# A change to a kernel

A Trainium2 kernel in raw Bass. Each change is traced through the code before it is run; then its result is given, and at the end why.

## The inputs

From the reference program:

~~~python
D_MODEL = 1024
BATCH = 1
SEQ = 1024
DEPTH = 1
CHUNK = 64
Q_BLOCK = 128
HEAD_DIM = 64
N_HEADS_FOX = 8
N_HEADS_DSA = 8
IDX_HEADS = 8
IDX_DIM = 64
TOPK_MAX = 256
ROPE_THETA = 10000.0
N_GROUPS = 4
EXPERTS_PER_GROUP = 8
N_EXPERTS = N_GROUPS * EXPERTS_PER_GROUP
TOP_K_INNER = 2
D_EXPERT = 512
EPS = 1e-6
W_FOX = N_HEADS_FOX * HEAD_DIM
W_DSA = N_HEADS_DSA * HEAD_DIM
IN_SPLITS = (W_FOX, W_FOX, W_FOX, N_HEADS_FOX,
             W_DSA, HEAD_DIM, HEAD_DIM,
             IDX_HEADS * IDX_DIM, IDX_DIM, IDX_HEADS,
             D_MODEL, D_MODEL)
IN_COLS = 3 * W_FOX + N_HEADS_FOX + W_DSA + 2 * HEAD_DIM + IDX_HEADS * IDX_DIM + IDX_DIM + IDX_HEADS + 2 * D_MODEL
N_ATTN_HEADS = 8
N_DELTA_HEADS = 8
ATTN_WIDTH = N_ATTN_HEADS * HEAD_DIM
DELTA_WIDTH = N_DELTA_HEADS * HEAD_DIM
MIX_WIDTH = ATTN_WIDTH + DELTA_WIDTH
DILATED_BRANCHES = ((128, 1), (512, 4), (2048, 16))
PAD_UNIT = 2048
N_BUCKETS = 32
MAX_DISTANCE = 2048
CONV_WIDTH = 4
NEG_INF = -1e30
def setup_inputs(seed=0):
    out = dict(first_inputs(seed))
    for name, value in second_inputs(seed + 1).items():
        if name != "x":
            out[name + "_2"] = value
    return out
def setup_inputs(seed=0):
    import zlib
    import numpy as np
    out = dict(_drawn_inputs(seed))
    spreads = {}
    factors = {'ada_b': 2.975,
     'norm1_g': 5.06,
     'norm2_g': 2.759,
     'b_gate': 8.0,
     'qn_fox': 8.0,
     'kn_fox': 8.0,
     'qn_dsa': 8.0,
     'kn_dsa': 8.0,
     'router_b_grp': 8.0,
     'router_b_exp': 8.0,
     'norm_attn_g_2': 4.325,
     'rel_bias_2': 3.257,
     'delta_norm_g_2': 8.0,
     'norm_ffn_g_2': 3.701}
    for name, (base, spread) in spreads.items():
        noise = np.random.default_rng([zlib.crc32(name.encode()), seed]).standard_normal(out[name].shape)
        drawn = base * np.exp(spread * noise) if base else spread * noise
        out[name] = __import__('jax').numpy.asarray(drawn.astype(out[name].dtype))
    for name, factor in factors.items():
        out[name] = (out[name] * factor).astype(out[name].dtype)
    return out
~~~

## The kernel

This version passes the check below. Parts that the changes do not touch are left out, as marked.

~~~python
from contextlib import ExitStack, contextmanager
import numpy as np
import concourse.bass as bass
from concourse import mybir
P = 128
S = 1024
D = 1024
NT = S // P
KD = D // P
H = 8
DH = 64
W = H * DH
CH = 512
EPS = 1e-6
NEG = -1e30
FIRST_CHUNKS = 2 * D // CH
C_FQ, C_FK, C_FV, C_FLOG = 0, W, 2 * W, 3 * W
# ... lines 18 to 22 left out
C_IW = C_IK + DH
C_GATE = C_IW + H
# ... lines 25 to 40 left out
        self.eng, self.sem, self.count, self.base = eng, sem, 0, 0
# ... lines 42 to 61 left out
    for sem in g.sems:
        nc.release_semaphore(sem)
    g.sems.clear()
def rows(dram):
    return dram.rearrange("(t p) n -> p t n", p=P)
def row_bcast(vec, n):
    return vec.rearrange("(a n) -> a n", a=1).broadcast_to([P, n])
def row_sums(nc, row, w, cT, c):
    for half in range(2):
# ... lines 71 to 77 left out
        last = nc.tensor.matmul(out[:, j:j + 1], row[:, j * P:(j + 1) * P], pick[:, :], start=True, stop=True)
    return last
def modulation(nc, g):
    NJ = 6 * D // P
    with stage(nc, g) as ctx:
        sb = lambda name, shape, dt=F32: ctx.enter_context(nc.sbuf_tensor(name, shape, dt))
        pb = lambda name, shape: ctx.enter_context(nc.psum_tensor(name, shape, F32))
        w = [sb(f"ada{n}", [P, KD, CH]) for n in range(FIRST_CHUNKS)]
        row = [sb(f"mod_row{b}", [P, CH]) for b in range(2)]
        vec_rows = sb("vec_rows", [6 * KD, P])
        bias_rows = [sb(f"bias_rows{b}", [NJ, P]) for b in range(2)]
        biasT, cT = g.biasT, g.cT
# ... lines 90 to 92 left out
        small = g.sem("mod_small")
# ... lines 94 to 96 left out
        summed, row_copied, turned = g.sem("mod_summed"), g.sem("mod_row_copied"), g.sem("mod_turned")
        picked = g.sem("mod_picked")
        smalls = [(g.ident[:, :], g.d["c_ident"]), (bias_rows[0][:, :], g.d["ada_b"][0].rearrange("(r p) -> r p", p=P)),
                  (bias_rows[1][:, :], g.d["b_ada_2"][0].rearrange("(r p) -> r p", p=P))]
# ... lines 101 to 138 left out
        def _(dve):
# ... lines 140 to 151 left out
    sb = lambda name, shape: ctx.enter_context(nc.sbuf_tensor(name, shape, F32))
# ... lines 153 to 155 left out
    def sem(name):
        g.sems.append(nc.alloc_semaphore(name))
        return g.sems[-1]
    g.sem = sem
# ... lines 160 to 162 left out
    g.biasT, g.cT = sb("biasT", [P, 96]), sb("cT", [P, 2 * KD])
# ... lines 164 to 166 left out
    g.chain = lambda eng: Chain(eng, g.sem(f"chain{nc.next_id()}"))
    return g
def sparse_columns(nc, g, x_dram, hT, dqT, dkT, iqT, ikT, dv, wi, scratch, space, aT):
    G = H + 1
    HF = DH // 2
    REST = 3 * DH + H
    with stage(nc, g) as ctx:
        sb = lambda n, shape, dt=F32: ctx.enter_context(nc.sbuf_tensor("sc_" + n, shape, dt))
        bank = [ctx.enter_context(nc.psum_tensor(f"sc_bank{b}", [P, CH], F32)) for b in range(8)]
# ... lines 176 to 184 left out
        sem = lambda n: g.sem("sc_" + n)
        x_loaded = [sem(f"x_loaded{b}") for b in range(2)]
        squared, scaled, x_flipped, normed, gained = (sem(n) for n in ("squared", "scaled", "x_flipped", "normed", "gained"))
        rest_loaded, dq_loaded, iq_loaded, small = sem("rest_loaded"), sem("dq_loaded"), sem("iq_loaded"), sem("small")
# ... lines 189 to 195 left out
        smalls = [(pos_i[:, :, :], g.d["positions"][0].rearrange("(t p u) -> p t u", p=P, u=1)), (inv[:, :], row_bcast(g.d["c_inv"], HF))]
# ... lines 197 to 201 left out
        def _(sp):
            def load_x(t):
                sp.dma_start(x[t % 2][:, :], rows(x_dram)[:, t, :]).then_inc(x_loaded[t % 2], 16)
# ... lines 205 to 215 left out
            w, w_vector = side_buffers(space, aT)
# ... lines 217 to 220 left out
        def _(pe):
# ... lines 222 to 228 left out
            def product(t, w, to, loaded, count, copied, done):
# ... lines 230 to 262 left out
        def _(act):
# ... lines 264 to 317 left out
        def _(dve):
# ... lines 319 to 385 left out
def side_work():
    columns = [C_FQ, C_FK, C_FV] + list(range(C_GATE, N1, CH))
    vectors = list(range(FIRST_CHUNKS * CH, 6 * D, CH))
    logs = [("log", 0, t) for t in range(NT)]
    tasks = []
# ... lines 391 to 393 left out
    tasks = logs + tasks
# ... lines 395 to 411 left out
def load_vector(nc, g, eng, w, n):
    c = side_work()[1][n]
    eng.dma_start(w, g.d["ada_w"][0].rearrange("(k p) n -> p k n", p=P)[:, :, c:c + CH]).then_inc(g.vector_loaded, 16)
def choose(nc, g, iqT, ikT, mask, hT, wi, space, aT):
    HALF = [slice(0, DH), slice(DH, P)]
    with stage(nc, g) as ctx:
        sb = lambda n, shape, dt=F32: ctx.enter_context(nc.sbuf_tensor("ch_" + n, shape, dt))
# ... lines 419 to 422 left out
        w, w_vector = side_buffers(space, aT)
        w_log = sb("w_log", [P, KD, H])
        OUTS = 4
        out = [sb(f"out{b}", [P, CH]) for b in range(OUTS)]
        side_ps = [ctx.enter_context(nc.psum_tensor(f"ch_side{b}", [P, CH], F32)) for b in range(2)]
        row = [sb(f"row{b}", [P, CH]) for b in range(2)]
# ... lines 429 to 431 left out
        rectified, used = g.sem("ch_rectified"), g.sem("ch_used")
# ... lines 433 to 448 stand in the diff
                if i in turn_behind and turn_behind[i] + 1 < len(vectors):
                    sp.wait_ge(weighed, 4 * (turn_behind[i] + 1))
                    load_vector(nc, g, sp, w_vector, turn_behind[i] + 1)
        @block.tensor
        def _(pe):
            def side(i, kind, n, t):
                if i >= 2:
                    pe.wait_ge(side_copied, i - 1)
                if kind == "log":
                    pe.wait_ge(log_loaded, 16)
                    by, width = w_log, H
                else:
                    pe.wait_ge(g.columns_loaded[n % 2], 16 * (n // 2 + 1))
                    by, width = w[n % 2], CH
# ... lines 463 to 465 left out
            def turn(k):
                pe.wait_ge(weighed, 4 * (k + 1))
                if k == 0:
                    pe.wait_ge(one_set, 1)
                row_columns(nc, mod_ps[:, 4 * k:4 * k + 4], row[k % 2], one).then_inc(turned, 1)
# ... lines 471 to 490 left out
        def _(act):
            def side(i, kind, n, t):
                act.wait_ge(side_done, i + 1)
                c, width = (C_FLOG, H) if kind == "log" else (columns[n], CH)
# ... lines 495 to 502 stand in the diff
                if u >= 2:
# ... lines 504 to 507 left out
                for kind, n, tile in shares[u]:
                    side(i, kind, n, tile)
                    i += 1
            for kind, n, tile in left:
                side(i, kind, n, tile)
                i += 1
            for b in range(OUTS):
# ... lines 515 to 533 stand in the diff
            def gather(t, p):
                u = (t - first) * (H // 2) + p
# ... lines 536 to 552 left out
            for t in range(first, NT):
                w = (t + 1) * P
                sc = score[t % 2][:, 0:w]
                dve.wait_ge(used, H * (t - first + 1))
# ... lines 557 to 563 left out
            dve.wait_ge(turned, len(vectors))
            cols = slice(FIRST_CHUNKS * CH // P, 6 * D // P)
            chain(nc.vector.tensor_tensor(g.modT[:, cols], mod_ps[:, 0:4 * len(vectors)], g.biasT[:, cols], ALU.add))
def attending(nc, g, dqT, dkT, dv, mask, space, dsa, aT):
    PAIRS = H // 2
    HALF = [slice(0, DH), slice(DH, P)]
    with stage(nc, g) as ctx:
        sb = lambda n, shape, dt=F32: ctx.enter_context(nc.sbuf_tensor("ad_" + n, shape, dt))
# ... lines 572 to 580 left out
        lf, tmp, before = (space[:, 13 * D + 3 * P + n * NT * H:13 * D + 3 * P + (n + 1) * NT * H].rearrange("p (t h) -> p t h", h=H) for n in range(3))
# ... lines 582 to 591 left out
        sem = lambda n: g.sem("ad_" + n)
        qk_loaded, v_loaded, lf_loaded, small = sem("qk_loaded"), sem("v_loaded"), sem("lf_loaded"), sem("small")
# ... lines 594 to 597 left out
        biased, logged, f_ready, cumulated, lined, ones_set = (sem(n) for n in ("biased", "logged", "f_ready", "cumulated", "lined", "ones_set"))
        scored, reduced, exped = [sem(f"scored{a}") for a in range(2)], sem("reduced"), sem("exped")
        flipped, copied = sem("flipped"), [sem(f"copied{b}") for b in range(2)]
        weighted, inverted, taken = sem("weighted"), sem("inverted"), sem("taken")
        units = [(fox, t, p) for fox in (False, True) for t in range(NT) for p in range(PAIRS)]
        U, DSA = len(units), NT * PAIRS
# ... lines 604 to 628 left out
        out_v = g.d["w_out"][0].rearrange("(k p) n -> p k n", p=P)
        smalls = [(tri[:, :], g.d["c_tri"]), (f_bias[:, :], row_bcast(g.d["b_fgt"][0], H)), (causal[:, :], g.d["c_causal"])]
# ... lines 631 to 633 left out
        def _(sp):
            def load_plain(t):
                if t >= 2:
                    sp.wait_ge(restored, PAIRS * (t - 1))
                sp.dma_start(plain[t % 2], g.d["decay_line"][:, t * P:(t + 1) * P].unsqueeze(0).broadcast_to([P, H, P])).then_inc(plain_loaded[t % 2], 16)
            sp.dma_start(lf[:, :, :], rows(g.d["proj1"])[:, :, C_FLOG:C_FLOG + H]).then_inc(lf_loaded, 16)
            for dst, src in smalls:
                sp.dma_start(dst, src).then_inc(small, 16)
            sp.dma_start(qk, rows(g.d["proj1"])[:, :, C_FQ:C_FQ + 2 * W]).then_inc(qk_loaded, 16)
            sp.dma_start(v, rows(g.d["proj1"])[:, :, C_FV:C_FV + W]).then_inc(v_loaded, 16)
            sp.wait_ge(line_stored, 16)
# ... lines 645 to 660 stand in the diff
            for t in range(NT):
# ... lines 662 to 665 left out
            for t in range(NT):
                nc.gpsimd.tensor_tensor(by_head(qk[:, t, :]), by_head(qk[:, t, :]), q_stat[:, t, :].unsqueeze(2).broadcast_to([P, 2 * H, DH]), ALU.mult).then_inc(normed, 1)
            def mask_block(t):
                pool.wait_ge(plain_loaded[t % 2], 16 * (t // 2 + 1))
                nc.gpsimd.tensor_tensor(decay[:, :, t * P:(t + 1) * P], plain[t % 2], causal[:, :].unsqueeze(1).broadcast_to([P, H, P]), ALU.add).then_inc(masked, 1)
            pool.wait_ge(small, 16 * len(smalls))
# ... lines 672 to 679 left out
        def _(pe):
# ... lines 681 to 774 left out
        def _(act):
# ... lines 776 to 822 left out
        def _(dve):
# ... lines 824 to 844 left out
            def result(T):
                fox, t, _ = units[T * PAIRS]
# ... lines 847 to 849 left out
                first = 0 if fox else PAIRS
# ... lines 851 to 856 left out
            for u in range(U):
# ... lines 858 to 869 left out
                if u == U_BIAS:
                    dve.wait_ge(lf_loaded, 16)
                    TT(lf[:, :, :], lf[:, :, :], f_bias[:, :].unsqueeze(1).broadcast_to([P, NT, H]), ALU.add).then_inc(biased, 1)
# ... lines 873 to 897 left out
                    dve.sem_inc(turned_copied[0], 1)
# ... lines 899 to 906 stand in the diff
        dkT, v, wi = sb("dkT", [P, S]), sb("v", [P, NT, DH]), sb("wi", [P, NT, H])
        dqT = dsa[:, 0:H // 2 * S].rearrange("p (h s) -> p h s", s=S)
        mask = dsa[:, H // 2 * S:H // 2 * S + mask_offset(NT)]
        with ExitStack() as inner:
            hT = space[:, 0:KD * S].rearrange("p (k s) -> p k s", s=S)
            iqT = space[:, KD * S:KD * S + H // 2 * S].rearrange("p (h s) -> p h s", s=S)
            ikT = inner.enter_context(nc.sbuf_tensor("at_ikT", [P, S], F32))
            sparse_columns(nc, g, x_dram, hT, dqT, dkT, iqT, ikT, v, wi, mask, space, aT)
            choose(nc, g, iqT, ikT, mask, hT, wi, space, aT)
        attending(nc, g, dqT, dkT, v, mask, space, dsa, aT)
NG, EG, NE, F = 4, 8, 32, 512
# ... lines 918 to 920 left out
def joining(nc, g, space, dsa, aT):
# ... lines 922 to 924 left out
    with stage(nc, g) as ctx:
        sb = lambda n, shape, dt=F32: ctx.enter_context(nc.sbuf_tensor("jn_" + n, shape, dt))
        bank = [ctx.enter_context(nc.psum_tensor(f"jn_bank{b}", [P, CH], F32)) for b in range(8)]
# ... lines 928 to 935 stand in the diff
        w = sb("w", [P, KD, R])
# ... lines 937 to 959 left out
        for t in range(NT):
            chunk_at["first", t] = len(chunk_at)
            if t % 2 == 1:
                chunk_at["second", t] = len(chunk_at)
        turns = {t: [n for (_, at), n in chunk_at.items() if at == t - 1 or (t == 2 and at == 0)] for t in range(2, NT + 2)}
        EARLY = NT - 2
        logit_bank = lambda t: bank[5] if t < EARLY else bank[2 + t - EARLY]
# ... lines 967 to 976 stand in the diff
        to_exp, from_exp = sem("to_exp"), sem("from_exp")
        onehot, counted, iota, ranked = sem("onehot"), sem("counted"), sem("iota"), sem("ranked")
        picked, owned, owners, placed, weighted, told, valued, tabled, owners_at, sorted_ = (sem(n) for n in ("picked", "owned", "owners", "placed", "weighted", "told", "valued", "tabled", "owners_at", "sorted"))
# ... lines 980 to 982 left out
        smalls = [(w[:, :, 0:NG], g.d["router_w_grp"][0].rearrange("(k p) n -> p k n", p=P)),
                  (w[:, :, NG:R], g.d["router_w_exp"][0].rearrange("(k p) n -> p k n", p=P)),
                  (bias[:, 0:NG], row_bcast(g.d["router_b_grp"][0], NG)), (bias[:, NG:R], row_bcast(g.d["router_b_exp"][0], NE)),
                  (pick[:, :], row_bcast(g.d["c_pick"], NE)), (tri[:, :], g.d["c_tri_strict"])]
        block = ctx.enter_context(nc.Block())
        @block.sync
        def _(sp):
            def load_gate(t):
# ... lines 991 to 1008 stand in the diff
                    sp.wait_ge(x_stored[t % 2], 16 * (t // 2))
                    load_x(t)
                load_mod(chunk_at["first", t] + 1)
                if t + 2 < NT:
                    sp.wait_ge(mixed, 2 * (t + 1))
                    load_gate(t + 2)
                if ("second", t) in chunk_at and t + 1 < NT:
                    load_mod(chunk_at["second", t] + 1)
            w13, w2 = expert_weights(space, aT)
            sp.wait_ge(product, 2 * NT)
            sp.dma_start(w2[0], g.d["exp_w2"][0, 0].rearrange("(k p) f -> p k f", p=P)).then_inc(g.w2_loaded[0], 16)
            sp.wait_ge(mixed, 2 * NT)
            sp.dma_start(w13[0][0], g.d["exp_w1"][0, 0].rearrange("(k p) f -> p k f", p=P)).then_inc(g.w1_loaded[0], 16)
            sp.wait_ge(weighed, KD * CHUNKS)
            sp.dma_start(w13[0][1], g.d["exp_w3"][0, 0].rearrange("(k p) f -> p k f", p=P)).then_inc(g.w3_loaded[0], 16)
        @block.tensor
        def _(pe):
            def merge(t, c):
                pe.wait_ge(proj_loaded[c], 32)
                if t >= 1:
                    pe.wait_ge(taken, 2 * (t - 1) + c + 1)
                for s in range(2):
                    for k in range(K):
                        last = nc.tensor.matmul(bank[2 * c + s][:, :], aT[:, s * K + k, t * P:(t + 1) * P], w_proj[:, s, k, cols(c)], start=k == 0, stop=k == K - 1)
                last.then_inc(product, 1)
            def flip_m(t):
                pe.wait_ge(mixed, 2 * t + 2)
                if t == 1:
                    pe.wait_ge(m_copied, 1)
                elif t >= 2:
                    pe.wait_ge(x_copied, t - 1)
                for k in range(KD):
# ... lines 1041 to 1047 stand in the diff
                    if c == 1:
                        pe.wait_ge(l_taken, min(t, EARLY))
# ... lines 1050 to 1056 stand in the diff
                if t + 1 < NT:
                    pe.wait_ge(m_copied, t + 2)
# ... lines 1059 to 1063 left out
            def logit(t):
                if t == 0:
                    pe.wait_ge(small, 16 * len(smalls))
                pe.wait_ge(x_copied, t + 1)
                pe.wait_ge(added, 2 * t + 2)
                if t >= EARLY:
                    pe.wait_ge(taken, 2 * NT)
                for n in turns[t + 2]:
                    pe.wait_ge(weighed, KD * (n + 1))
# ... lines 1073 to 1076 left out
            def count(n, to, tiles):
                flat = lambda a: a[:, tiles, :].rearrange("p a b -> p (a b)")
                pe.wait_ge(onehot, n + 1)
                pe.wait_ge(taken, 2 * NT)
                nc.tensor.matmul(to, tri[:, :], flat(t32), start=True, stop=False)
                return nc.tensor.matmul(to, ones[:, :], flat(ahead), start=False, stop=True)
            for k in range(KD):
# ... lines 1084 to 1101 stand in the diff
            logit(NT - 2)
            flip_x(NT - 1)
# ... lines 1104 to 1115 left out
            pe.wait_ge(weighted, 1)
            for i in range(2 * NT):
                last = nc.tensor.matmul(bank[4][:, 0:TABLE], picks[0][:, i, :], in_block[1][:, i, :], start=i == 0, stop=i == 2 * NT - 1)
            last.then_inc(valued, 1)
        @block.scalar
# ... lines 1121 to 1127 stand in the diff
                if t >= 2:
                    act.wait_ge(projected, 2 * (t - 1))
                for n in range(2):
                    last = nc.scalar.copy(mT[t % 2][:, 4 * n:4 * n + 4, :], by_tile(bank[6 + n]))
# ... lines 1132 to 1158 left out
            nc.scalar.activation(t4[:, :, :], t4[:, :, :], ACT.Exp)
# ... lines 1160 to 1171 stand in the diff
            nc.gpsimd.iota(place[:, :], [[0, 1]], base=0, channel_multiplier=1, **exact).then_inc(iota, 1)
            nc.gpsimd.iota(empty[:, :], [[0, 1]], base=SLOTS + 1, channel_multiplier=1, **exact).then_inc(iota, 1)
            nc.gpsimd.iota(code[:, :, :], [[4 * P, NT], [1, 2]], base=1, channel_multiplier=4, **exact).then_inc(iota, 1)
            nc.gpsimd.memset(g.entries[:, :, :], 0).then_inc(iota, 1)
            for t in range(NT + 2):
                if t >= 2:
                    pool.wait_ge(added, 2 * (t - 2) + 2)
# ... lines 1179 to 1186 stand in the diff
            pool.wait_ge(iota, 6)
            pool.wait_ge(product, 2 * NT)
            for n, tiles in enumerate((range(EARLY), range(EARLY, NT))):
# ... lines 1190 to 1199 left out
        def _(dve):
# ... lines 1201 to 1208 left out
            V.tensor_copy(gate1[:, CH:D], bank[5][:, :]).then_inc(gate_set, 1)
            def mix(t, c):
                dve.wait_ge(product, 2 * t + c + 1)
                dve.wait_ge(opened, t + 1)
# ... lines 1213 to 1216 left out
                TT(open_[1], open_[1], bank[2 * c + 1][:, :], ALU.mult).then_inc(taken, 1)
# ... lines 1218 to 1232 left out
            def weigh(at, t):
                if (at, t) in chunk_at:
                    n = chunk_at[at, t]
                    dve.wait_ge(mod_loaded, 16 * (n + 1))
                    if n >= ACCS:
                        dve.wait_ge(l_taken, min(t_ - 1 for t_, ns in turns.items() if n - ACCS in ns))
                    to = acc[n % ACCS][:, :]
                    TS(to, w_mod[:, 0, :], g.cT[:, KD:KD + 1], None, ALU.mult).then_inc(weighed, 1)
                    for k in range(1, KD):
                        dve.wait_ge(weighed, KD * n + k)
                        V.scalar_tensor_tensor(to, w_mod[:, k, :], g.cT[:, KD + k:KD + k + 1], to, ALU.mult, ALU.add).then_inc(weighed, 1)
# ... lines 1244 to 1284 left out
            for t in range(NT):
# ... lines 1286 to 1293 stand in the diff
                    residual(t - 1, 0)
                    weigh("second", t)
                    residual(t - 1, 1)
            early, late = slice(0, EARLY), slice(EARLY, NT)
            scale_rows(NT - 2)
            route(early)
            residual(NT - 1, 0)
            residual(NT - 1, 1)
# ... lines 1302 to 1314 left out
            chain(TT(both[:, :, :, :], o[:, :, :, :], start[:, :].unsqueeze(1).unsqueeze(1).broadcast_to([P, NT, 2, NE]), ALU.mult))
            chain(V.tensor_reduce(block_at[:, :, :], both[:, :, :, :], AX, ALU.add))
            chain(TT(block_at[:, :, :], block_at[:, :, :], turn[:, :, :], ALU.add))
            pairs = lambda a, half: a[:, half * NT // 2:(half + 1) * NT // 2, :].rearrange("p t j -> p (t j)").unsqueeze(2).broadcast_to([P, NT, TABLE])
            for half in range(2):
                TT(in_block[0][:, half * NT:(half + 1) * NT, :], blocks_iota[:, :].unsqueeze(1).broadcast_to([P, NT, TABLE]), pairs(block_at, half), ALU.is_equal).then_inc(placed, 1)
            TT(tmp[:, :], end[:, :], place[:, 0:1].broadcast_to([P, NE]), ALU.is_le).then_inc(owners_at, 1)
            dve.wait_ge(owners_at, 1)
            chain(V.tensor_reduce(owner[:, :], tmp[:, :], AX, ALU.add))
            TS(owner[:, :], owner[:, :], float(NE - 1), None, ALU.min).then_inc(owned, 1)
            dve.wait_ge(told, 1)
            dve.wait_ge(iota, 6)
            codes = bank[3][:, 0:TABLE]
            chain(TS(token_i[:, :], codes, 0.25, -0.375, ALU.mult, ALU.add))
            V.tensor_copy(g.entries[:, :, 0], token_i[:, :]).then_inc(tabled, 1)
            dve.wait_ge(owners, 1)
# ... lines 1331 to 1346 left out
            TT(in_block[1], in_block[0], weight[:, :, :].rearrange("p t j -> p (t j)").unsqueeze(2).broadcast_to([P, 2 * NT, TABLE]), ALU.mult).then_inc(weighted, 1)
# ... lines 1348 to 1354 left out
def experts(nc, g, space, dsa, aT):
    with stage(nc, g) as ctx:
        sb = lambda n, shape, dt=F32: ctx.enter_context(nc.sbuf_tensor("ex_" + n, shape, dt))
# ... lines 1358 to 1372 left out
        sem = lambda n: g.sem("ex_" + n)
# ... lines 1374 to 1386 left out
        def _(sp):
            turns = pairs_but_one(sp)
            expert_of = lambda n: sp.value_load(g.experts[0:1, n], min_val=0, max_val=NE - 1)
            def load_up(expert, b):
                for s, (wd, loaded) in enumerate(((g.d["exp_w1"], w1_loaded), (g.d["exp_w3"], w3_loaded))):
                    src = wd[0].rearrange("e (k p) f -> p e k f", p=P)[:, bass.ds(expert, 1), :, :]
                    sp.dma_start(w13[b][s].unsqueeze(1), src).then_inc(loaded[b], 16)
            def load_down(expert, b):
                src = g.d["exp_w2"][0].rearrange("e (k p) f -> p e k f", p=P)[:, bass.ds(expert, 1), :, :]
# ... lines 1396 to 1408 left out
        def _(pool):
# ... lines 1410 to 1431 left out
        def _(pe):
# ... lines 1433 to 1488 left out
        def _(act):
# ... lines 1490 to 1507 left out
        def _(dve):
# ... lines 1509 to 1527 left out
def weave(*streams):
    ahead = [[place, s] for s in streams for place in [next(s, None)] if place is not None]
    while ahead:
        first = min(ahead, key=lambda a: a[0])
# ... lines 1532 to 1538 left out
        self.sem, self.names = sem, names
# ... lines 1540 to 1553 left out
def mixer(nc, g):
    WC = 3 * W
    PAIRS = H // 2
    with stage(nc, g) as ctx:
        sb = lambda n, shape: ctx.enter_context(nc.sbuf_tensor("mx_" + n, shape, F32))
        duo = [ctx.enter_context(nc.psum_tensor(f"mx_duo{b}", [P, 2, CH], F32)) for b in range(4)]
        bank = [duo[b // 2][:, b % 2, :] for b in range(8)]
# ... lines 1561 to 1614 left out
        sem = lambda n: g.sem("mx_" + n)
# ... lines 1616 to 1621 left out
        product, copied, stored = sem("product"), sem("copied"), [sem(f"stored{b}") for b in range(4)]
        small, zeroed, padded = sem("small"), sem("zeroed"), sem("padded")
# ... lines 1624 to 1641 left out
        scored, reduced, exped, flipped = [sem(f"scored{a}") for a in range(2)], sem("reduced"), sem("exped"), sem("flipped")
        e_copied, weighted, inverted, taken, yT_stored = [sem(f"e_copied{b}") for b in range(2)], sem("weighted"), sem("inverted"), sem("taken"), sem("yT_stored")
# ... lines 1644 to 1656 left out
        for kind in ("z", "v"):
# ... lines 1658 to 1661 left out
        for kind in ("q", "k"):
# ... lines 1663 to 1675 left out
        U = len(order)
# ... lines 1677 to 1696 left out
        smalls = [(dt[:, :], row_bcast(g.d["dt_bias_2"][0], H)), (alog[:, :], row_bcast(g.d["a_log_2"][0], H)),
                  (cum[:, :], g.d["c_cum64"]), (last_sel[:, :, :], g.d["c_last"][:, 0:2, :]), (own[:, :], g.d["c_last"][:, 2, :]),
                  (gain[:, :], row_bcast(g.d["delta_norm_g_2"][0], DH))]
# ... lines 1700 to 1728 left out
            def project():
                yield -19.0
                sp.dma_start(w_ba[:, :, :], w_v[:, :, C_B:C_B + 2 * H]).then_inc(w_loaded[3], 16)
                for c in range(3):
                    yield -18.5 if c == 0 else N3_PACE * c - 1.0
                    sp.dma_start(w_qkv[c], w_v[:, :, C_QKV + c * CH:C_QKV + (c + 1) * CH]).then_inc(w_loaded[c], 16)
                yield N3_PACE * 3 - 1.0
                for dst, src in smalls:
                    sp.dma_start(dst, src).then_inc(small, 16)
# ... lines 1738 to 1843 left out
            def project():
                for n, (at, kind, t, c) in enumerate(jobs):
                    ps = bank[n % 2]
                    yield at
                    if n >= 2:
                        pe.wait_ge(copied, n - 1)
                    if kind == "ba":
                        pe.wait_ge(n_done, 2 * t + 2)
                        pe.wait_ge(w_loaded[3], 16)
                        for k in range(KD):
                            last = nc.tensor.matmul(ps[:, 0:2 * H], hT[:, k, t * P:(t + 1) * P], w_ba[:, k, :], start=k == 0, stop=k == KD - 1)
                        last.then_inc(product, 1)
                        continue
                    if kind == "qkv":
                        pe.wait_ge(w_loaded[c], 16)
                    elif kind in "zv":
                        pe.wait_ge(half_loaded[c], 16 * (1 + (kind == "v")))
                    else:
                        pe.wait_ge(half_loaded[c // 2], 16 * (3 + (kind == "k")))
                    for k in range(KD):
                        if kind == "qkv":
                            last = nc.tensor.matmul(ps[:, :], hT[:, k, t * P:(t + 1) * P], w_qkv[c][:, k, :], start=k == 0, stop=k == KD - 1)
                        elif kind in "zv":
                            last = nc.tensor.matmul(ps[:, 0:256], hT[:, k, t * P:(t + 1) * P], w_half[c][:, k, :], start=k == 0, stop=k == KD - 1)
                        else:
                            last = nc.tensor.matmul(ps[:, :], w_half[c // 2][:, k, (c % 2) * P:(c % 2 + 1) * P], hT[:, k, t * CH:(t + 1) * CH],
                                                    start=k == 0, stop=k == KD - 1)
                    last.then_inc(product, 1)
# ... lines 1872 to 2106 left out
            def project():
                chain = g.chain(act)
                for n, (at, kind, t, c) in enumerate(jobs):
                    yield at + (1.2 if kind == "ba" else 3.6 if kind in "zv" else 7.0)
                    act.wait_ge(product, n + 1)
                    ps = bank[n % 2]
                    if kind == "ba":
                        nc.scalar.copy(ab[:, t, :], ps[:, 0:2 * H]).then_inc(copied, 1)
                    elif kind in ("q", "k"):
                        to = qT if kind == "q" else kT
                        nc.scalar.mul(to[:, c, t * CH:(t + 1) * CH], ps[:, :], DH ** -0.5 if kind == "q" else 1.0).then_inc(copied, 1)
                    else:
                        i = kept.index(n)
                        if i >= 4:
                            act.wait_ge(stored[i % 4], 16 * (i // 4))
                        wide_ = CH if kind == "qkv" else 256
                        nc.scalar.copy(out[i % 4][:, 0:wide_], ps[:, 0:wide_]).then_inc(copied, 1)
# ... lines 2124 to 2488 left out
def ending(nc, g):
# ... lines 2490 to 2496 left out
    with stage(nc, g) as ctx:
        sb = lambda n, shape: ctx.enter_context(nc.sbuf_tensor("en_" + n, shape, F32))
        bank = [ctx.enter_context(nc.psum_tensor(f"en_bank{b}", [P, CH], F32)) for b in range(8)]
# ... lines 2500 to 2502 left out
        w_out = region[:, 0:KD * D].rearrange("p (k n) -> p k n", n=D)
# ... lines 2504 to 2513 left out
        gate1, gate2 = part[:, 0:2, :].rearrange("p a n -> p (a n)"), mixed_up[:, 0:D]
# ... lines 2515 to 2522 left out
        sem = lambda n: g.sem("en_" + n)
        w_loaded, y_loaded, yT_loaded, x_loaded = [sem(f"w_loaded{c}") for c in range(2)], [sem(f"y_loaded{b}") for b in range(2)], [sem(f"yT_loaded{b}") for b in range(2)], [sem(f"x_loaded{t}") for t in range(NT)]
        gate_row, gate_set, y_flipped, y_copied = sem("gate_row"), sem("gate_set"), sem("y_flipped"), sem("y_copied")
        projected, added, squared, scaled, flipped, normed = (sem(n) for n in ("projected", "added", "squared", "scaled", "flipped", "normed"))
        gained, prepared = sem("gained"), sem("prepared")
        up_loaded, mixed, made, put, joined, silued, multiplied = [sem(f"up_loaded{b}") for b in range(2)], *(sem(n) for n in ("mixed", "made", "put", "joined", "silued", "multiplied"))
        raw_loaded, a_mixed, b_mixed, stepped, lowered = [sem(f"raw_loaded{b}") for b in range(len(raw))], *(sem(n) for n in ("a_mixed", "b_mixed", "stepped", "lowered"))
        held, gathered, summed = sem("held"), sem("gathered"), sem("summed")
        gain_loaded, gate2_row, gate2_set, rooted, done, stored = sem("gain_loaded"), sem("gate2_row"), sem("gate2_set"), sem("rooted"), sem("done"), [sem(f"stored{b}") for b in range(2)]
        shift, scale = g.modT[:, 72:72 + KD], g.modT[:, 72 + KD:72 + 2 * KD]
        gains = g.gainT[:, 3 * KD:4 * KD]
        out_v = g.d["w_out_2"][0].rearrange("(k p) n -> p k n", p=P)
# ... lines 2535 to 2623 left out
            def project(t, c):
                pe.wait_ge(w_loaded[c], 16)
                if t >= 2:
                    pe.wait_ge(added, 2 * (t - 2) + c + 1)
                for k in range(KD):
                    last = nc.tensor.matmul(bank[4 + 2 * (t % 2) + c][:, :], yT[t % 2][:, k, :], w_out[:, k, c * CH:(c + 1) * CH], start=k == 0, stop=k == KD - 1)
                last.then_inc(projected, 1)
# ... lines 2631 to 2755 left out
        def _(act):
# ... lines 2757 to 2830 left out
        def _(dve):
# ... lines 2832 to 3033 left out
def program(nc, d):
    with ExitStack() as ctx:
# ... lines 3036 to 3044 left out
        g = shared(nc, ctx, d)
# ... lines 3046 to 3051 stand in the diff
        with ExitStack() as first:
            space = first.enter_context(nc.sbuf_tensor("space", [P, 16 * D], F32))
            aT = first.enter_context(nc.sbuf_tensor("aT", [P, KD, S], F32))
            dsa = first.enter_context(nc.sbuf_tensor("dsa", [P, H // 2 * S + mask_offset(NT)], F32))
            attentions(nc, g, x, space, dsa, aT)
            g.entries = first.enter_context(nc.sbuf_tensor("entries", [P, TABLE, 4], I32))
            joining(nc, g, space, dsa, aT)
            experts(nc, g, space, dsa, aT)
# ... lines 3060 to 3078 left out
~~~

## The check

Each version is built for the chip and then run in the instruction-level simulator with its race detector on. The run must end, and the outputs must be finite and agree with the reference within bounds. A version can fail by a data race, a semaphore race, a deadlock, NaN or inf, wrong values, a read of memory that it has not written, or a refusal by the build. The simulator fills memory that was never written with NaN and refuses most reads of bytes that still belong to an earlier tile.

## Change 1, to the kernel above

~~~diff
--- before.py
+++ after.py
@@ -433,16 +433,25 @@
         log_loaded, side_done, side_copied = g.sem("ch_log_loaded"), g.sem("ch_side_done"), g.sem("ch_side_copied")
         stored = [g.sem(f"ch_stored{b}") for b in range(OUTS)]
         weighed, turned, one_set = g.sem("ch_weighed"), g.sem("ch_turned"), g.sem("ch_one_set")
+        gate_bias = sb("gate_bias", [P, 2 * D])
+        bias_loaded, biased = g.sem("ch_bias_loaded"), g.sem("ch_biased")
         first = TOPK // P
         pairs = score_pairs()
         columns, vectors, tasks, shares, left = side_work()
         turn_behind = {NT + 7 * n + 6: n for n in range(len(vectors))}
+        gate_at = lambda kind, n: columns[n] - C_GATE if kind == "column" and columns[n] >= C_GATE else None
+        gates = [i for i, (kind, n, t) in enumerate(tasks) if gate_at(kind, n) is not None]
         flat = lambda t, w: t[:, :, :].rearrange("p a b -> p (a b)")[:, 0:w]
         block = ctx.enter_context(nc.Block())
         @block.sync
         def _(sp):
             sp.dma_start(w_log[:, :, :], g.d["w_in"][0].rearrange("(k p) n -> p k n", p=P)[:, :, C_FLOG:C_FLOG + H]).then_inc(log_loaded, 16)
+            sp.dma_start(gate_bias[:, :], row_bcast(g.d["b_gate"][0], 2 * D)).then_inc(bias_loaded, 16)
             for i, (kind, n, t) in enumerate(tasks):
+                if i in gates:
+                    c = columns[n]
+                    sp.wait_ge(biased, gates.index(i) + 1)
+                    sp.dma_start(rows(g.d["proj1"])[:, t, c:c + CH], out[i % OUTS][:, :]).then_inc(stored[i % OUTS], 16)
                 if kind == "column" and t == NT - 1 and n + 2 < len(columns):
                     sp.wait_ge(side_done, i + 1)
                     load_columns(nc, g, sp, w, n + 2)
@@ -495,8 +504,9 @@
                 if i >= OUTS:
                     act.wait_ge(stored[i % OUTS], 16 * (i // OUTS))
                 nc.scalar.copy(out[i % OUTS][:, 0:width], side_ps[i % 2][:, 0:width]).then_inc(side_copied, 1)
-                act.wait_ge(side_copied, i + 1)
-                act.dma_start(rows(g.d["proj1"])[:, t, c:c + width], out[i % OUTS][:, 0:width]).then_inc(stored[i % OUTS], 16)
+                if i not in gates:
+                    act.wait_ge(side_copied, i + 1)
+                    act.dma_start(rows(g.d["proj1"])[:, t, c:c + width], out[i % OUTS][:, 0:width]).then_inc(stored[i % OUTS], 16)
             i = 0
             for u, (t, p) in enumerate(pairs):
                 act.wait_ge(dots, u + 1)
@@ -515,19 +525,34 @@
                 act.wait_ge(stored[b], 16 * len(range(b, len(tasks), OUTS)))
         @block.gpsimd
         def _(pool):
+            TT = nc.gpsimd.tensor_tensor
             nc.gpsimd.memset(one[:, :], 1.0).then_inc(one_set, 1)
-            for n in range(len(vectors)):
-                pool.wait_ge(g.vector_loaded, 16 * (n + 1))
-                if n >= 2:
-                    pool.wait_ge(turned, n - 1)
-                TT = nc.gpsimd.tensor_tensor
-                TT(w_vector, w_vector, g.cT[:, 0:KD].unsqueeze(2).broadcast_to([P, KD, CH]), ALU.mult).then_inc(weighed, 1)
-                pool.wait_ge(weighed, 4 * n + 1)
-                TT(w_vector[:, 0:4, :], w_vector[:, 0:4, :], w_vector[:, 4:8, :], ALU.add).then_inc(weighed, 1)
-                pool.wait_ge(weighed, 4 * n + 2)
-                TT(w_vector[:, 0:2, :], w_vector[:, 0:2, :], w_vector[:, 2:4, :], ALU.add).then_inc(weighed, 1)
-                pool.wait_ge(weighed, 4 * n + 3)
-                TT(row[n % 2][:, :], w_vector[:, 0, :], w_vector[:, 1, :], ALU.add).then_inc(weighed, 1)
+            def weigh(n, step):
+                if step == 0:
+                    pool.wait_ge(g.vector_loaded, 16 * (n + 1))
+                    TT(w_vector, w_vector, g.cT[:, 0:KD].unsqueeze(2).broadcast_to([P, KD, CH]), ALU.mult).then_inc(weighed, 1)
+                    return
+                pool.wait_ge(weighed, 4 * n + step)
+                if step < 3:
+                    half = KD >> step
+                    TT(w_vector[:, 0:half, :], w_vector[:, 0:half, :], w_vector[:, half:2 * half, :], ALU.add).then_inc(weighed, 1)
+                else:
+                    if n >= 2:
+                        pool.wait_ge(turned, n - 1)
+                    TT(row[n % 2][:, :], w_vector[:, 0, :], w_vector[:, 1, :], ALU.add).then_inc(weighed, 1)
+            def add_bias(i):
+                _, n, _ = tasks[i]
+                c = columns[n] - C_GATE
+                if i == gates[0]:
+                    pool.wait_ge(bias_loaded, 16)
+                pool.wait_ge(side_copied, i + 1)
+                TT(out[i % OUTS][:, :], out[i % OUTS][:, :], gate_bias[:, c:c + CH], ALU.add).then_inc(biased, 1)
+            for i in range(NT, len(tasks)):
+                if i in gates:
+                    add_bias(i)
+                n, step = divmod(i - NT, 7)
+                if 1 <= step <= 4 and n < len(vectors):
+                    weigh(n, step - 1)
         @block.vector
         def _(dve):
             chain = g.chain(dve)
@@ -645,16 +670,23 @@
             load_plain(0)
             load_plain(1)
             w_proj, w_out = joining_weights(space, dsa)
+            gate = joining_gates(space)
+            gate_v = rows(g.d["proj1"])[:, :, C_GATE:C_GATE + 2 * D]
             sp.wait_ge(reduced, 2 * DSA)
             for c in range(2):
                 for s in range(2):
                     sp.dma_start(w_proj[:, s, :, c * CH:(c + 1) * CH], proj_v[s][:, :, c * CH:(c + 1) * CH]).then_inc(g.proj_loaded[c], 16)
+            sp.dma_start(gate[0], gate_v[:, 0, :]).then_inc(g.first_gates[0], 16)
             for t in range(2, NT):
                 load_plain(t)
             sp.wait_ge(restored, PAIRS * (NT - 1))
-            sp.dma_start(w_out[0], out_v[:, :, 0:CH]).then_inc(g.out_loaded[0], 16)
-            sp.wait_ge(weighted, U)
-            sp.dma_start(w_out[1], out_v[:, :, CH:D]).then_inc(g.out_loaded[1], 16)
+            sp.dma_start(w_out[0][0], out_v[:, 0:4, 0:CH]).then_inc(g.out_loaded[0], 16)
+            for a in range(2):
+                sp.wait_ge(scored[a], U)
+            sp.dma_start(gate[1], gate_v[:, 1, :]).then_inc(g.first_gates[1], 16)
+            sp.dma_start(w_out[0][1], out_v[:, 4:8, 0:CH]).then_inc(g.out_loaded[0], 16)
+            for half in range(2):
+                sp.dma_start(w_out[1][half], out_v[:, 4 * half:4 * half + 4, CH:D]).then_inc(g.out_loaded[1], 16)
         @block.gpsimd
         def _(pool):
             pool.wait_ge(qk_loaded, 16)
@@ -899,8 +931,10 @@
             result(U // PAIRS - 1)
 def joining_weights(space, dsa):
     w_proj = dsa[:, 0:2 * W // P * D].rearrange("p (s k n) -> p s k n", s=2, n=D)
-    w_out = [space[:, a * D:(a + 4) * D].rearrange("p (k n) -> p k n", n=CH) for a in (12, 0)]
+    w_out = [[space[:, a * D:(a + 2) * D].rearrange("p (k n) -> p k n", n=CH) for a in halves] for halves in ((12, 4), (0, 2))]
     return w_proj, w_out
+def joining_gates(space):
+    return [space[:, a * D:(a + 2) * D] for a in (14, 6)]
 def attentions(nc, g, x_dram, space, dsa, aT):
     with ExitStack() as ctx:
         sb = lambda name, shape: ctx.enter_context(nc.sbuf_tensor("at_" + name, shape, F32))
@@ -928,8 +962,8 @@
         by_tile = lambda b: b[:, :].rearrange("p (k n) -> p k n", n=P)
         w_proj, w_out = joining_weights(space, dsa)
         proj_loaded, out_loaded = g.proj_loaded, g.out_loaded
-        gate_bias, gate1 = sb("gate_bias", [P, 2, D]), sb("gate1", [P, D])
-        gate = [space[:, (4 + 2 * b) * D:(6 + 2 * b) * D].rearrange("p (s n) -> p s n", n=D) for b in range(2)]
+        gate1 = sb("gate1", [P, D])
+        gate = [a.rearrange("p (s n) -> p s n", n=D) for a in joining_gates(space)]
         merged, mT = [sb(f"merged{b}", [P, D]) for b in range(2)], [sb(f"mT{b}", [P, KD, P]) for b in range(2)]
         x, xn, hT = [sb(f"x{b}", [P, D]) for b in range(2)], [sb(f"xn{b}", [P, D]) for b in range(2)], [sb(f"hT{b}", [P, KD, P]) for b in range(2)]
         stat, gain = sb("stat", [P, 2 * NT]), sb("gain", [P, KD])
@@ -967,10 +1001,10 @@
         sem = lambda n: g.sem("jn_" + n)
         mod_loaded, weighed = sem("mod_loaded"), sem("weighed")
         gate_loaded, x_loaded = ([sem(f"{n}_loaded{b}") for b in range(2)] for n in ("gate", "x"))
-        bias_loaded, small = sem("bias_loaded"), sem("small")
+        small = sem("small")
         gate_row, gate_set, gained = sem("gate_row"), sem("gate_set"), sem("gained")
         m_flipped, m_copied, x_flipped, x_copied = (sem(n) for n in ("m_flipped", "m_copied", "x_flipped", "x_copied"))
-        product, taken, biased, opened, mixed = (sem(n) for n in ("product", "taken", "biased", "opened", "mixed"))
+        product, taken, opened, mixed = (sem(n) for n in ("product", "taken", "opened", "mixed"))
         projected, added, squared, scaled = (sem(n) for n in ("projected", "added", "squared", "scaled"))
         x_stored, xn_stored = ([g.swdge_sem(f"jn_{n}_stored{b}") for b in range(2)] for n in ("x", "xn"))
         logits, l_taken = sem("logits"), sem("l_taken")
@@ -991,18 +1025,15 @@
                 sp.dma_start(gate[t % 2][:, :, :].rearrange("p a b -> p (a b)"), rows(g.d["proj1"])[:, t, C_GATE:C_GATE + 2 * D]).then_inc(gate_loaded[t % 2], 16)
             def load_x(t):
                 sp.dma_start(x[t % 2][:, :], rows(g.d["x"][0])[:, t, :]).then_inc(x_loaded[t % 2], 16)
-            sp.dma_start(gate_bias[:, :, :].rearrange("p a b -> p (a b)"), row_bcast(g.d["b_gate"][0], 2 * D)).then_inc(bias_loaded, 16)
-            load_gate(0)
-            load_gate(1)
-            load_x(0)
-            load_x(1)
-            for dst, src in smalls:
-                sp.dma_start(dst, src).then_inc(small, 16)
             def load_mod(n):
                 if n >= 1:
                     sp.wait_ge(weighed, KD * n)
                 sp.dma_start(w_mod, g.d["w_ada_2"][0].rearrange("(k p) n -> p k n", p=P)[:, :, n * CH:(n + 1) * CH]).then_inc(mod_loaded, 16)
             load_mod(0)
+            load_x(0)
+            load_x(1)
+            for dst, src in smalls:
+                sp.dma_start(dst, src).then_inc(small, 16)
             for t in range(NT):
                 if t >= 2:
                     sp.wait_ge(scaled, t - 1)
@@ -1041,7 +1072,7 @@
                     last = nc.tensor.transpose(by_tile(bank[6 + k // 4])[:, k % 4, :], merged[t % 2][:, k * P:(k + 1) * P], g.ident[:, :])
                 last.then_inc(m_flipped, 1)
             def project(t, c):
-                pe.wait_ge(out_loaded[c], 16)
+                pe.wait_ge(out_loaded[c], 32)
                 pe.wait_ge(m_copied, t + 1)
                 if t >= 1:
                     pe.wait_ge(added, 2 * (t - 1) + c + 1)
@@ -1050,7 +1081,7 @@
                 else:
                     pe.wait_ge(gate_set, 1)
                 for k in range(KD):
-                    last = nc.tensor.matmul(bank[4 + c][:, :], mT[t % 2][:, k, :], w_out[c][:, k, :], start=k == 0, stop=k == KD - 1)
+                    last = nc.tensor.matmul(bank[4 + c][:, :], mT[t % 2][:, k, :], w_out[c][k // 4][:, k % 4, :], start=k == 0, stop=k == KD - 1)
                 last.then_inc(projected, 1)
             def flip_x(t):
                 pe.wait_ge(scaled, t + 1)
@@ -1084,18 +1115,20 @@
                 column = g.modT[:, 2 * KD + k:2 * KD + k + 1].broadcast_to([P, P])
                 last = nc.tensor.matmul(by_tile(bank[4 + k // 4])[:, k % 4, :], column, g.ident[:, :], start=True, stop=True)
             last.then_inc(gate_row, 1)
-            for t in range(NT):
-                merge(t, 0)
+            merge(0, 0)
+            merge(0, 1)
+            merge(1, 0)
+            flip_m(0)
+            for t in range(1, NT):
                 if t >= 2:
+                    merge(t, 0)
                     flip_x(t - 2)
                 merge(t, 1)
                 if t >= 2:
                     logit(t - 2)
-                if t >= 1:
-                    project(t - 1, 0)
+                project(t - 1, 0)
                 flip_m(t)
-                if t >= 1:
-                    project(t - 1, 1)
+                project(t - 1, 1)
             project(NT - 1, 0)
             flip_x(NT - 2)
             project(NT - 1, 1)
@@ -1121,7 +1154,9 @@
         def _(act):
             chain = g.chain(act)
             def open_gate(t):
-                act.wait_ge(biased, t + 1)
+                act.wait_ge(g.first_gates[t % 2], 16)
+                if t >= 2:
+                    act.wait_ge(gate_loaded[t % 2], 16 * (t // 2))
                 nc.scalar.activation(gate[t % 2][:, :, :], gate[t % 2][:, :, :], ACT.Sigmoid).then_inc(opened, 1)
             def copy_m(t):
                 act.wait_ge(m_flipped, t + 1)
@@ -1160,12 +1195,6 @@
             nc.scalar.activation(weight[:, :, 1], weight[:, :, 1], ACT.Exp).then_inc(from_exp, 1)
         @block.gpsimd
         def _(pool):
-            def bias_gate(t):
-                pool.wait_ge(gate_loaded[t % 2], 16 * (t // 2 + 1))
-                nc.gpsimd.tensor_tensor(gate[t % 2][:, :, :], gate[t % 2][:, :, :], gate_bias[:, :, :], ALU.add).then_inc(biased, 1)
-            chain = g.chain(pool)
-            pool.wait_ge(bias_loaded, 16)
-            bias_gate(0)
             exact = dict(allow_small_or_imprecise_dtypes=True)
             nc.gpsimd.iota(rows_iota[:, :], [[1, P]], base=0, channel_multiplier=0, **exact).then_inc(iota, 1)
             nc.gpsimd.iota(blocks_iota[:, :], [[1, TABLE]], base=0, channel_multiplier=0, **exact).then_inc(iota, 1)
@@ -1179,8 +1208,6 @@
                     pool.dma_start(rows(g.d["x1"])[:, t - 2, :], x[t % 2][:, :]).then_inc(x_stored[t % 2], 16)
                     pool.wait_ge(scaled, t - 1)
                     pool.dma_start(rows(g.d["xn2"])[:, t - 2, :], xn[t % 2][:, :]).then_inc(xn_stored[t % 2], 16)
-                if t + 1 < NT:
-                    bias_gate(t + 1)
             for b in range(2):
                 pool.wait_ge(x_stored[b], 16 * (NT // 2))
                 pool.wait_ge(xn_stored[b], 16 * (NT // 2))
@@ -1286,8 +1313,11 @@
                 if t >= 2:
                     scale_rows(t - 2)
                 mix(t, 0)
-                weigh("first", t)
+                if t >= 1:
+                    weigh("first", t)
                 mix(t, 1)
+                if t == 0:
+                    weigh("first", t)
                 if t >= 2:
                     take(t - 2)
                 if t >= 1:
@@ -3046,6 +3076,7 @@
         x = d["x"][0]
         modulation(nc, g)
         g.proj_loaded, g.out_loaded = ([nc.alloc_semaphore(f"{n}_loaded{c}") for c in range(2)] for n in ("proj", "out"))
+        g.first_gates = [nc.alloc_semaphore(f"first_gate_loaded{b}") for b in range(2)]
         g.columns_loaded, g.vector_loaded = [nc.alloc_semaphore(f"columns_loaded{b}") for b in range(2)], nc.alloc_semaphore("vector_loaded")
         g.w1_loaded, g.w3_loaded, g.w2_loaded, g.gathered = ([nc.alloc_semaphore(f"{n}{b}") for b in range(2)]
                                                              for n in ("w1_loaded", "w3_loaded", "w2_loaded", "rows_gathered"))
~~~

### Trace

1. Hunks in order.
   - `choose`: adds `gate_bias` [P, 2*D], `bias_loaded`, `biased`, `gates`; SP stores the gate tasks from `out[i % OUTS]`.
   - `choose` ACT: stores non-gate tasks only.
   - `choose` Pool: `weigh(n, step)` is spread over the tasks, with `add_bias(i)` between.
   - `attending` SP: loads both first gates, and `w_out` as four halves; `wait_ge(weighted, U)` becomes waits on both `scored`.
   - `joining_weights`, new `joining_gates`: regions of `space` change.
   - `joining`: `gate_bias`, `biased`, `bias_loaded` and `bias_gate` go; the gate comes from the new regions.
   - `joining` PE: `out_loaded` at 32, `w_out[c][k // 4]`, new order of merges.
   - `joining` ACT: `open_gate` waits on `first_gates` and `gate_loaded`.
   - `joining` DVE: the first `weigh` moves behind `mix(0, 1)`.
   - `program`: allocates `g.first_gates`.

2. Task counts in `choose`. Columns are 3 plus 2048/512 = 4 gates, so 7; with 8 tiles that is 56, plus 8 logs gives 64 tasks. Vectors: (6144-2048)/512 = 8. The Pool loop covers i = 8..63, so `divmod(i - NT, 7)` gives n = 0..7 with steps 0..6. Every vector gets its four weigh steps; `weighed` reaches 32, as `turn(7)` wants.

3. Do the weigh steps keep their order? Step 1 uses `half = 8 >> 1 = 4`, step 2 uses 2, step 3 adds planes 0 and 1. Their waits are 4n+1, 4n+2, 4n+3, matching the old ones. The `turned` wait now guards only the write of `row[n % 2]`, the only thing PE reads there. `w_vector` is reloaded after `weighed` 4(n+1). Sound.

4. Can SP, Pool, ACT and PE wait in a ring? Gate i on SP needs `biased`, hence Pool's `add_bias(i)`, hence `side_copied` i+1. Vector n is loaded by SP at i = 7n+7 and first used by Pool at i = 7n+9. For n = 4: loaded at 35, used at 37; SP reaches 35 with only `biased` for tasks up to 35, which Pool adds before 37. ACT's copy of i needs the store of i-4, which sits earlier in both queues. All edges point to earlier tasks, as far as PE's unprinted loop lets this be seen.

5. Do two queues incrementing `stored[b]` confuse a wait? Task 32 uses slot 0; ACT waits `stored[0]` at 128, all eight earlier stores of that slot. SP's next increment follows `side_copied`, then `biased`, so it comes after that wait. Each wait sees every earlier increment complete. ACT's final waits count all 16 stores of each slot, so `proj1` is complete before the stage ends.

6. Is `add_bias` legal? Pool reads and writes SBUF only, fp32, 512 columns; `c` runs 0, 512, 1024, 1536 in a 2048-column `gate_bias`, loaded before `bias_loaded` 16. ACT's copy is complete at `side_copied`. The added 8 KiB in `choose` cannot be totalled from the printed lines.

7. New regions of `space`, in units of D: `w_out[0]` = 12..14 and 4..6; `w_out[1]` = 0..2 and 2..4; gates = 14..16 and 6..8. Formerly `w_out` was 12..16 and 0..4, the gates 4..6 and 6..8. The new pieces are disjoint from each other. So 4..6 has changed from a gate buffer to weights, and 14..16 from weights to a gate.

8. Are those regions free in `attending` when loaded? The placement of `plain`, `qk` and `v` is in lines left out, so neither gate 0's early load nor the replacement of `weighted` by `scored` is decided here.

9. Gate semaphores in `joining`: t = 0, 1 wait only `first_gates`; t = 2 waits `gate_loaded[0]` at 16, t = 4 at 32, t = 7 `gate_loaded[1]` at 48. Loads of tiles 2, 4, 6 and 3, 5, 7 give exactly these. `load_gate(t + 2)` follows `mixed` 2(t+1). Closed. `out_loaded` at 32 matches two DMAs of 16 each, and k = 0..7 splits into halves 0 and 1.

10. PE order: merges (0,0), (0,1), (1,0), then `flip_m(0)`; the loop at t = 1 does `merge(1,1)`. Every merge appears once, and `product` keeps DVE's order. `merge(1,0)` waits `taken` 1, which `mix(0,0)` gives. `weigh("first", 0)` still precedes the weigh at t = 1, so the chunk order holds.

11. Who else writes the region whose owner changed? SP's tail is unchanged: `sp.wait_ge(mixed, 2 * NT)`, then `sp.dma_start(w13[0][0], ...exp_w1...)`. The definition of `expert_weights(space, aT)` is left out, but the passing code pins the target. An expert's w1 is [P, 8, 512], which is 4D; w2 is also 4D. Double-buffered w13 takes 16D, the size of `space`, and w2 takes 8D, the size of `aT`; `w2[0]` waiting on `product` agrees with `aT`. In the passing version 0..4 and 12..16 were `w_out`, still read by `project` after `mixed` 16, so a load there at that point would already have raced. `w13[0][1]` waits for the last `weighed`, the guard of the 4D `w_mod`; `dsa` has little room beyond the 8D of `w_proj`, so `w_mod` is in 8..12. `w13[0][0]`, guarded by `mixed` alone, is thus the former gate area, 4..8. No hunk moves it.

12. Does `mixed` 2*NT = 16 now cover every reader of 4..8? It covers gate 1 in 6..8. `w_out[0][1]` in 4..6 is read by `project(t, 0)` for k = 4..7. At the end, `flip_m(7)` waits `mixed` 16, then ACT copies to `mT`, then `project(7, 0)` waits `m_copied` 8. So the last reader starts only after `mixed` 16, the same event that releases SP's DMA.

13. Might another wait hold SP back? Before the tail, SP at t = 7 waits `scaled` 6, `x_stored[1]` 48 and `weighed` for chunks through `("first", 7)`, which is weighed between `mix(7, 0)` and `mix(7, 1)`. `product` 16 is also earlier. None depends on `project(7, 0)`. The Trainium skill's page on DMA leaves ordering of a DMA to semaphore waits, and none connects PE's read with this write. Expert weights may replace half of the projection weights for the last tile.

14. Weighing: the choose pipeline, the gate counts and the PE reorder hold. The unordered pair is SP's load of `w13[0][0]` over `w_out[0][1]` against `project(7, 0)`; it exists on every schedule, since nothing orders the two, and the race detector should report it. The `attending` loads are undecided and, if bad, would be races too. The forecast is a data race. The one inference is the hidden placement of `w13[0][0]`, which the old guards fix closely.

Verdict before the run: it fails with a data race (chance of passing: 9 in 100).

### Result

The version failed with a data race.

~~~text
RaceCondition: Single-core race (core 0)
WRITE(space) without proper synchronization with prior op READ(space) which is PE instruction #2995, but this WRITE is only synchronized with PE instructions through #2978. The current op is SDMA packets on HWDGE queue of SP (qSPDynamicHW) engines 0,1,2,3,4,5,6,7,8,9,10,11,12,13,14,15 (#146 on engine 0).
Prior Instruction I-8170 :  PE Matmult out=[dt.float32@jn_bank4_set:[[512, 128], [1, 512]]] in=[dt.float32@space_set+4096:[[16384, 128], [1, 512]], dt.float32@jn_mT0_set+512:[[1024, 128], [1, 128]]] start_tensor_calc=False stop_tensor_calc=False tile_size=(128, 128) tile_position=(0, 0) 
Current Instruction I-7615 :  SP DMACopy wait:S[jn_mixed]>=16 out=[dt.float32@space_set+4096:[[16384, 128], [512, 8], [1, 512]]] in=[dt.float32@exp_w1_set:[[512, 128], [65536, 8], [1, 512]]] queue=qSPDynamicHW mode=Copy oob_is_err=True cce_op=AluOpType.bypass single_packet=False ant_dge_precooked=True  update:S[w1_loaded0]+=16
~~~

## Trying a fix

Step 12 found it. The WRITE is `w13[0][0]`, waiting `jn_mixed` >= 16; READ #2995, `space_set+4096`, is `w_out[0][1]`, k = 4. `jn_mT0` makes that read an even tile's, likely `project(6, 0)`: it too follows `merge(7, 1)` unguarded. SP needs all `project(t, 0)` finished.

~~~diff
--- before.py
+++ after.py
@@ -1050,4 +1050,5 @@
             sp.dma_start(w2[0], g.d["exp_w2"][0, 0].rearrange("(k p) f -> p k f", p=P)).then_inc(g.w2_loaded[0], 16)
             sp.wait_ge(mixed, 2 * NT)
+            sp.wait_ge(projected, 2 * NT - 1)
             sp.dma_start(w13[0][0], g.d["exp_w1"][0, 0].rearrange("(k p) f -> p k f", p=P)).then_inc(g.w1_loaded[0], 16)
             sp.wait_ge(weighed, KD * CHUNKS)
~~~

PE issues the projections in tile order, column 0 first, so count 15 of `projected` is the completion of `project(7, 0)`, the last reader of 4..6; `mixed` still covers gate 1. Increment 16 follows 15 on PE, so the wait is sound. No printed PE wait needs SP's tail, so no ring forms. No space is added. The remaining risk is a later fault that this race hid, in `experts` or in wrong values. Chance of passing: 88 in 100.

The patched version failed with a data race.

~~~text
RaceCondition: Single-core race (core 0)
READ(jn_blocks_iota) without proper synchronization with prior op WRITE(jn_blocks_iota) which is Pool instruction #124, but this READ is only synchronized with Pool instructions through #122.
Prior Instruction I-8503 :  PL Iota out=[dt.float32@jn_blocks_iota_set:[[51, 128], [1, 51]]] pattern=[[1, 51]] base=0 channel_multiplier=0  update:S[jn_iota]++1
Current Instruction I-9181 : DVE TensorTensor wait:S[chain8589]>=87 out=[dt.float32@dsa_set+6144:[[8704, 128], [1, 408]]] in=[dt.float32@jn_blocks_iota_set:[[51, 128], [0, 8], [1, 51]], dt.float32@jn_block_at_set:[[16, 128], [1, 8], [0, 51]]] op=AluOpType.is_equal  update:S[jn_placed]++1
~~~

### A second try, on top of the first

The first fault is gone; this one it had hidden. DVE's I-9181, the `is_equal` into `in_block[0]`, reads `jn_blocks_iota` with a wait on its own chain alone. The write is Pool's #124, I-8503, the second of six increments of `iota`, and DVE is ordered only behind Pool #122. DVE's printed `dve.wait_ge(iota, 6)` stands after this read and after the `is_le` that reads `place`. Before the change, Pool ran `bias_gate(1)` behind the iotas; its `biased` released ACT's `open_gate(1)`, whose `opened` `mix(1, c)` awaits. Removing `bias_gate` set the race off by cutting that path. The repair must order DVE behind the writes of `blocks_iota` and `place`: one wait at 6 ahead of the `placed` loop mends both, without bringing the bias back.

~~~diff
--- before.py
+++ after.py
@@ -1348,4 +1348,5 @@
             chain(TT(block_at[:, :, :], block_at[:, :, :], turn[:, :, :], ALU.add))
             pairs = lambda a, half: a[:, half * NT // 2:(half + 1) * NT // 2, :].rearrange("p t j -> p (t j)").unsqueeze(2).broadcast_to([P, NT, TABLE])
+            dve.wait_ge(iota, 6)
             for half in range(2):
                 TT(in_block[0][:, half * NT:(half + 1) * NT, :], blocks_iota[:, :].unsqueeze(1).broadcast_to([P, NT, TABLE]), pairs(block_at, half), ALU.is_equal).then_inc(placed, 1)
~~~

Four iotas are printed from `rows_iota` on besides `empty`, and with the `memset` of `entries` they make six increments, issued at the head of Pool's stream before any wait there. The earlier wait therefore cannot close a ring, and it covers `blocks_iota` and `place`. No space is added. What remains is another reader in left-out lines that leaned on `biased`, or a fault in `experts`; DVE's earlier reads have likely been passed by the detector. Chance of passing: 84 in 100.

The patched version passed the check.

The run confirms both waits in the simulator; it was not run on a chip. They cure both races and keep the change. Given up: the `w13[0][0]` load, and the `w13[0][1]` load queued behind it, can no longer overlap `project(7, 0)`. The later `dve.wait_ge(iota, 6)` is now redundant. The second cause rests on printed lines; which left-out lines read the tables was not shown. No hunk was tested alone.

## Why change 1 failed

The rule for the first race comes from the code: an overwrite must be ordered after every reader of the region, here by a wait that counts the last reader or something ordered after it. In `joining` before the change, 4D..8D of `space` held only the two gates ahead of that load, and `mixed` at 16 covered their readers. The fifteenth increment of `projected` covers the new reader, since matmuls complete in program order by the Trainium skill's page on TensorE.

The second race has the matching rule: a table written by one engine may be read by another only behind a wait or a barrier that reaches the write. The order had come only in passing, through `biased` and `opened`. The wait at 6 on `iota` names the writes themselves.

On a chip, the DMA could overwrite weights still to be read and give wrong projections (not run).

The trace in hindsight. Steps 11 and 12 decided the first race: the region 4D..8D, recovered from sizes and old guards, and the missing order after `mixed` 16. The message settles that placement, which step 11 had inferred from a left-out `expert_weights`.

Step 14 names too little where it says "The unordered pair is SP's load of `w13[0][0]` over `w_out[0][1]` against `project(7, 0)`": the reported reader is an even tile's, likely `project(6, 0)`. Step 13's "for the last tile" is short for the same reason: tiles 6 and 7 are exposed. Its "half of the projection weights" is also too much: 4D..6D is half of `w_out[0]`, a quarter of `w_out`.

Step 8's doubts about `attending` are settled for the simulator: the patched version passed with those loads unaltered.

The trace named no second fault. Step 1 lists that `biased` and `bias_gate` go, but no step asks what they had ordered besides the gates: the tables that Pool fills before `bias_gate(1)`.

To carry over. When a change gives a buffer region a new owner, find every later DMA into that region and check that its waits order it after the new owner's last reader, not only after the old one's. When it removes a semaphore, ask what else that semaphore had ordered.
